# A change to a kernel

A Trainium2 kernel in Tile. Each change is traced through the code before it is run; then its result is given, and at the end why.

## The inputs

From the reference program:

~~~python
D_MODEL = 1024
BATCH = 1
SEQ = 256
DEPTH = 2
HEAD_DIM = 64
BLOCK = 128
WINDOW = 128
A_Q_HEADS = 8
A_KV_HEADS = 2
A_GROUP = A_Q_HEADS // A_KV_HEADS
B_HEADS = 4
B_V_DIM = 2 * HEAD_DIM
D_FF = 2816
RMS_EPS = 1e-6
NEG_INF = -1e30
A_Q_COLS = A_Q_HEADS * HEAD_DIM
A_KV_COLS = A_KV_HEADS * HEAD_DIM
B_QK_COLS = B_HEADS * 2 * HEAD_DIM
B_V_COLS = B_HEADS * B_V_DIM
IN_COLS = A_Q_COLS + 2 * A_KV_COLS + 2 * B_QK_COLS + B_V_COLS
MIX_WIDTH = A_Q_COLS + B_V_COLS
SPLITS = list(np.cumsum([A_Q_COLS, A_KV_COLS, A_KV_COLS, B_QK_COLS, B_QK_COLS]))
kernel_name = "hybrid_swa_sink_diffattn_alibi_macaron"
_drawn_inputs = setup_inputs
def setup_inputs(seed: int = 0) -> dict:
    key = jax.random.key(seed)
    ks = jax.random.split(key, 24)
    f32 = jnp.float32
    def nrm(k, shape, scale):
        return jax.random.normal(k, shape, f32) * scale
    def gain(k, shape):
        return 1.0 + 0.02 * jax.random.normal(k, shape, f32)
    return {
        "x": jax.random.normal(ks[0], (BATCH, SEQ, D_MODEL), f32),
        "ffn1_norm": gain(ks[1], (DEPTH, D_MODEL)),
        "ffn1_w_gate": nrm(ks[2], (DEPTH, D_MODEL, D_FF), D_MODEL ** -0.5),
        "ffn1_w_up": nrm(ks[3], (DEPTH, D_MODEL, D_FF), D_MODEL ** -0.5),
        "ffn1_w_down": nrm(ks[4], (DEPTH, D_FF, D_MODEL), D_FF ** -0.5),
        "mix_norm": gain(ks[5], (DEPTH, D_MODEL)),
        "w_in": nrm(ks[6], (DEPTH, D_MODEL, IN_COLS), D_MODEL ** -0.5),
        "sink": nrm(ks[7], (DEPTH, A_Q_HEADS), 0.5),
        "lam_q1": nrm(ks[8], (DEPTH, HEAD_DIM), 0.1),
        "lam_k1": nrm(ks[9], (DEPTH, HEAD_DIM), 0.1),
        "lam_q2": nrm(ks[10], (DEPTH, HEAD_DIM), 0.1),
        "lam_k2": nrm(ks[11], (DEPTH, HEAD_DIM), 0.1),
        "diff_subln": gain(ks[12], (DEPTH, B_V_DIM)),
        "w_out": nrm(ks[13], (DEPTH, MIX_WIDTH, D_MODEL), MIX_WIDTH ** -0.5),
        "ffn2_norm": gain(ks[14], (DEPTH, D_MODEL)),
        "ffn2_w_gate": nrm(ks[15], (DEPTH, D_MODEL, D_FF), D_MODEL ** -0.5),
        "ffn2_w_up": nrm(ks[16], (DEPTH, D_MODEL, D_FF), D_MODEL ** -0.5),
        "ffn2_w_down": nrm(ks[17], (DEPTH, D_FF, D_MODEL), D_FF ** -0.5),
        "final_norm": gain(ks[18], (D_MODEL,)),
    }
def setup_inputs(seed=0):
    import zlib
    import numpy as np
    out = dict(_drawn_inputs(seed))
    spreads = {}
    factors = {'ffn1_norm': 4.012,
     'sink': 47.0,
     'lam_q1': 2.725,
     'diff_subln': 18.475,
     'ffn2_norm': 5.64,
     'final_norm': 8.422,
     'lam_k2': 4.095}
    for name, (base, spread) in spreads.items():
        noise = np.random.default_rng([zlib.crc32(name.encode()), seed]).standard_normal(out[name].shape)
        drawn = base * np.exp(spread * noise) if base else spread * noise
        out[name] = __import__('jax').numpy.asarray(drawn.astype(out[name].dtype))
    for name, factor in factors.items():
        out[name] = (out[name] * factor).astype(out[name].dtype)
    return out
~~~

## The kernel

This version passes the check below. Lines that stand in the diff are not repeated here, as marked.

~~~python
import math
from contextlib import ExitStack
import concourse.bass as bass
import concourse.tile as tile
from concourse import mybir
from concourse.masks import make_identity
from concourse._compat import with_exitstack
F32 = mybir.dt.float32
F32R = mybir.dt.float32r
AF = mybir.ActivationFunctionType
ALU = mybir.AluOpType
P = 128
D = 1024
S = 256
DEPTH = 2
FF = 2816
KC = D // P
FC = FF // P
HB = 4
EPS = 1e-6
QA, KA, VA, QB, KB, VB = 0, 512, 640, 768, 1280, 1792
BIG = 1e33
# ... lines 23 to 28 stand in the diff
    nc = tc.nc
    pe, act, dve, pool, sp = nc.tensor, nc.scalar, nc.vector, nc.gpsimd, nc.sync
    const = ctx.enter_context(tc.tile_pool(name="const", bufs=1))
# ... lines 32 to 44 stand in the diff
        return tp.tile(list(shape), dt, tag=tag, bufs=bufs, name=nm_(tag))
    f = lambda t: t.bitcast(F32)
# ... lines 47 to 52 stand in the diff
    def plain(w, c0, n, k0=0, kn=None):
        src = rows(w, c0, n, k0, kn)
        kn = src.shape[1]
        return (kn, n, lambda t: [(t, src)])
    def emit_load(i):
        kn, n, moves = specs[i]
# ... lines 59 to 73 stand in the diff
            else:
                views = [(raw.rearrange("p k (s c d) -> p c k s d", s=2, c=2)[:, c, a:b],
                          hi.rearrange("p k (c s d) -> p c k s d", s=2, c=2)[:, c, a:b],
# ... lines 77 to 90 stand in the diff
        def ffn_specs(wg, wu, wd, last):
            for b in range(FC // 2):
                specs.append(plain(wg[l], b * 256, 256))
                specs.append(plain(wu[l], b * 256, 256))
            if not last:
                for j in range(4):
                    for k0 in (0, 8, 16):
                        specs.append(plain(wd[l], j * 256, 256, k0, min(8, FC - k0)))
            else:
                for j in range(2):
                    for k0 in range(0, FC, 4):
# ... lines 102 to 119 stand in the diff
                return [
                    (t[0:64, 0:4], wo[0:256, c].rearrange("(k p) n -> p k n", p=64)),
                    (t[64:128, 0:4], wo[256:512, c].rearrange("(k p) n -> p k n", p=64)),
                    (t[:, 4:8], wo[512:1024, c].rearrange("(k p) n -> p k n", p=P)),
# ... lines 124 to 148 stand in the diff
    pool.iota(dist_i, pattern=[[P, 2], [-1, S]], base=0, channel_multiplier=1)
    distB = const.tile([P, 2, S], F32, name="distB")
    distA = const.tile([P, 2, S], F32, name="distA")
    dflat = distB.rearrange("p a b -> p (a b)")
    aflat = distA.rearrange("p a b -> p (a b)")
    dve.tensor_copy(aflat, dist_i)
    dve.scalar_tensor_tensor(dflat, in0=aflat, scalar=-1.0, in1=aflat, op0=ALU.mult, op1=ALU.max)
    dve.tensor_scalar(aflat, dflat, 128.5, BIG, op0=ALU.is_gt, op1=ALU.mult)
    dve.tensor_tensor(aflat, aflat, dflat, op=ALU.add)
    qscA = const.tile([P, 4], F32, name="qscA")
    qscB = const.tile([P, 4], F32, name="qscB")
    slopeA = [2.0 ** -(h + 1) for h in range(8)]
    slopeB = [2.0 ** -(2 * (h + 1)) for h in range(4)]
    for c in range(4):
        pool.memset(qscA[0:64, c:c + 1], -0.125 / slopeA[c])
        pool.memset(qscA[64:128, c:c + 1], -0.125 / slopeA[c + 4])
        pool.memset(qscB[:, c:c + 1], -0.125 / slopeB[c])
    snk = const.tile([P, DEPTH, 4, 2, 2], F32, name="snk")
    snk_in = const.tile([P, DEPTH * 8], F32, name="snk_in")
    pool.dma_start(snk_in, sink.rearrange("l h -> (l h)").partition_broadcast(P))
    sv = snk_in.rearrange("p (l s c) -> p l c s", l=DEPTH, s=2)
    for t in range(2):
        for l in range(DEPTH):
            pool.tensor_copy(snk[:, l, :, t, :], sv[:, l])
    nsnk = const.tile([P, DEPTH, 4, 2, 2], F32, name="nsnk")
    pool.tensor_scalar(nsnk.rearrange("p a b c d -> p (a b c d)"), snk.rearrange("p a b c d -> p (a b c d)"),
                       -1.0, 0.0, op0=ALU.mult, op1=ALU.add)
    lam_init = [0.8 - 0.6 * math.exp(-0.3 * l) for l in range(DEPTH)]
    lin = const.tile([P, 4, DEPTH * 64], F32, name="lin")
    for i, a in enumerate((lq1, lk1, lq2, lk2)):
        pool.dma_start(lin[:, i], a.rearrange("l d -> (l d)").partition_broadcast(P))
    lsum = const.tile([P, 2, DEPTH], F32, name="lsum")
    lpr = const.tile([P, 2, DEPTH * 64], F32, name="lpr")
    nlam = const.tile([P, DEPTH], F32, name="nlam")
    gsub = const.tile([P, DEPTH], F32, name="gsub")
    def make_lam():
        for i in range(2):
            pool.tensor_tensor(lpr[:, i], lin[:, 2 * i], lin[:, 2 * i + 1], op=ALU.mult)
        dve.tensor_reduce(lsum.rearrange("p a b -> p (a b)"),
                          lpr.rearrange("p a (l d) -> p (a l) d", l=DEPTH), axis=mybir.AxisListType.X, op=ALU.add)
        lex = const.tile([P, 2, DEPTH], F32, name="lex")
        act.activation(lex, lsum, AF.Exp)
        dve.tensor_tensor(nlam, lex[:, 1], lex[:, 0], op=ALU.subtract)
        for l in range(DEPTH):
            dve.tensor_scalar_add(nlam[:, l:l + 1], nlam[:, l:l + 1], -lam_init[l])
            dve.tensor_scalar_mul(gsub[:, l:l + 1], gcol[:, 48 + l:49 + l], 1.0 - lam_init[l])
    xt = const.tile([P, KC, S], F32, name="xt")
    def wide(acc, w, j, xs, kcs, first, last):
        hi, lo = w
        for i, (wk, xk) in enumerate(kcs):
            wh = hi[:, wk, j * P:(j + 1) * P]
            wl = lo[:, wk, j * P:(j + 1) * P]
            xv = xs[xk // 2][:, xk % 2]
            pe.matmul(acc, lhsT=wh, rhs=xv, start=first and i == 0, stop=False)
            pe.matmul(acc[:, 0:S], lhsT=wl, rhs=xv[:, 0:S], start=False, stop=last and i == len(kcs) - 1)
    def both(sl, n=2):
        c = tmp()
        t = tmp()
        act.copy(c[:, :n], sl[:, :n, S:512])
        dve.tensor_tensor(t[:, :n], sl[:, :n, 0:S], c[:, :n], op=ALU.add)
        return t
    def split(dst, src, scale=None):
        act.copy(dst[:, :, 0:S], src)
        dve.tensor_tensor(dst[:, :, S:512], src, f(dst[:, :, 0:S]), op=ALU.subtract)
    def bc(r, n=2):
        return r.unsqueeze(1).to_broadcast([P, n, S])
    class Norm:
        def __init__(self, g0):
            self.g0, self.xs = g0, []
            self.acc = tmp("acc", 2, (P, S))
        def pair(self, j):
            xs = blk()
            for i in range(2):
                g = gcol[:, self.g0 + 2 * j + i:self.g0 + 2 * j + i + 1]
                act.activation(xs[:, i, 0:S], xt[:, 2 * j + i], AF.Identity, scale=g)
                dve.scalar_tensor_tensor(xs[:, i, S:512], in0=xt[:, 2 * j + i], scalar=g, in1=f(xs[:, i, 0:S]),
                                         op0=ALU.mult, op1=ALU.subtract)
# ... lines 226 to 238 stand in the diff
            dve.tensor_scalar(ms, sl[:, 0, 0:2], 1.0 / D, EPS, op0=ALU.mult, op1=ALU.add)
            self.r = tmp("r", 2, (P, 2))
            pool.tensor_tensor(self.r, ms, mhalf[:, 0:2], op=ALU.pow)
            dg = tmp("dg", 1, (P, S))
            for t in range(2):
                dve.tensor_scalar_mul(dg[:, t * P:(t + 1) * P], ident, self.r[:, t:t + 1])
            pe.matmul(sl[:, 1, 0:S], lhsT=ones, rhs=dg, start=True, stop=True)
            self.R = tmp("R", 2, (P, S))
            act.copy(self.R, sl[:, 1, 0:S])
            self.hR = tmp("hR", 2, (P, S))
            act.mul(self.hR, sl[:, 1, 0:S], 0.5)
# ... lines 250 to 272 stand in the diff
        def finish(gs, us):
            g = both(gs)
            dve.tensor_tensor(g, g, bc(norm.R), op=ALU.mult)
            act.activation(g, g, AF.Silu)
            u = both(us)
            dve.tensor_tensor(u, u, g, op=ALU.mult)
            h = blk()
            split(h, u)
            hT.append(h)
        for b in range(FC // 2):
            if b == 0:
                wg = weights()
                wu = weights()
                gs, us = first_groups(norm, (wg, wu))
            else:
                gs = group(norm, weights())
                us = group(norm, weights())
            finish(gs, us)
# ... lines 291 to 347 stand in the diff
                    c = slice(a * 256, a * 256 + 256)
                    dve.tensor_tensor_reduce(out=e[:, t, c], in0=sl[:, t, c], in1=dist[:, t], scale=slopes[a],
# ... lines 350 to 419 stand in the diff
            for hh in range(2):
                for t in range(2):
                    for kc in range(2):
                        pe.transpose(tsl[:, kc, hh * 256 + t * P:hh * 256 + (t + 1) * P],
                                     a_b[2 * hp + hh][:, t, kc * P:(kc + 1) * P], ident)
            aT = blk(F32)
            act.copy(aT[:, 0], tsl[:, 0])
            dve.tensor_copy(aT[:, 1], tsl[:, 1])
            for hh in range(2):
                h = 2 * hp + hh
# ... lines 430 to 448 stand in the diff
            for a in range(2):
                for t in range(2):
                    for kc in range(2):
                        pe.transpose(tsl[:, kc, a * 256 + t * P:a * 256 + (t + 1) * P],
                                     p_a[c][:, t, a * 256 + kc * P:a * 256 + (kc + 1) * P], ident)
# ... lines 454 to 468 stand in the diff
                pe.transpose(tsl[:, h // 2, (h % 2) * 256 + t * P:(h % 2) * 256 + (t + 1) * P],
                             on[:, t, h * P:(h + 1) * P], ident)
        for hp in range(2):
            src = tsl[:, hp].rearrange("p (a n) -> p a n", a=2)
            dst = oT[2 + hp]
            act.activation(dst[:, :, 0:S], src, AF.Copy, scale=gsub[:, l:l + 1])
            dve.scalar_tensor_tensor(dst[:, :, S:512], in0=src, scalar=gsub[:, l:l + 1], in1=f(dst[:, :, 0:S]),
# ... lines 476 to 484 stand in the diff
        for w, s in ((w0, s0), (w1, s1)):
            for i in range(2):
                wide(s[:, i], w, i, oT, ka, True, False)
        for j, w, s in ((0, w0, s0), (1, w1, s1)):
            for i in range(2):
# ... lines 490 to 519 stand in the diff
        sl = slot()
        for c in range(KC):
            pe.transpose(sl[:, c // 4, (c % 4) * P:(c % 4 + 1) * P], xt[:, c, t * P:(t + 1) * P], ident)
        act.copy(xk[t][:, 0], sl[:, 0])
        dve.tensor_copy(xk[t][:, 1], sl[:, 1])
    gf = blk(F32)
    sp.dma_start(gf.rearrange("p a n -> p (a n)"), nf.partition_broadcast(P))
    ss = tmp("fss", 1, (P, 2, 2))
    for j in range(2):
        sl = slot()
        for k0 in range(0, FC, 4):
            hi, lo = weights()
            n = min(4, FC - k0)
            order = [(k, t) for k in range(n) for t in range(2)] if k0 + 4 < FC else [(k, t) for t in range(2) for k in range(n)]
            for k, t in order:
                kk = k0 + k
                hv = hT[kk // 2][:, kk % 2]
                hh, hl = hv[:, t * P:(t + 1) * P], hv[:, S + t * P:S + (t + 1) * P]
                pe.matmul(sl[:, t], lhsT=hh, rhs=hi[:, k], start=kk == 0, stop=False)
                pe.matmul(sl[:, t], lhsT=hl, rhs=hi[:, k], start=False, stop=False)
                pe.matmul(sl[:, t], lhsT=hh, rhs=lo[:, k], start=False, stop=kk == FC - 1)
        for t in range(2):
            dve.scalar_tensor_tensor(xk[t][:, j], in0=sl[:, t], scalar=norm2.hr[:, t:t + 1], in1=xk[t][:, j],
                                     op0=ALU.mult, op1=ALU.add)
            jk = tmp("tmp", 5)
            act.activation(jk.rearrange("p a n -> p (a n)"), xk[t][:, j], AF.Square, accum_out=ss[:, t, j:j + 1])
    rf = tmp("rf", 1, (P, 2))
    for t in range(2):
        dve.tensor_tensor(rf[:, t:t + 1], ss[:, t, 0:1], ss[:, t, 1:2], op=ALU.add)
        dve.tensor_scalar(rf[:, t:t + 1], rf[:, t:t + 1], 1.0 / D, EPS, op0=ALU.mult, op1=ALU.add)
        pool.tensor_tensor(rf[:, t:t + 1], rf[:, t:t + 1], mhalf[:, 0:1], op=ALU.pow)
        ob = blk(F32)
        for j in range(2):
            dve.scalar_tensor_tensor(ob[:, j], in0=xk[t][:, j], scalar=rf[:, t:t + 1], in1=gf[:, j],
                                     op0=ALU.mult, op1=ALU.mult)
            sp.dma_start(out[0, t * P:(t + 1) * P, j * 512:(j + 1) * 512], ob[:, j])
_INS = ["x", "ffn1_norm", "ffn1_w_gate", "ffn1_w_up", "ffn1_w_down", "mix_norm", "w_in", "sink",
        "lam_q1", "lam_k1", "lam_q2", "lam_k2", "diff_subln", "w_out",
        "ffn2_norm", "ffn2_w_gate", "ffn2_w_up", "ffn2_w_down", "final_norm"]
_OUTS = [((1, S, D), "float32")]
def kernel(**inputs):
    import numpy as _np
    import concourse.bacc as _bacc
    import concourse.tile as _tile
    from concourse import mybir as _mybir
    from concourse.bass_utils import run_bass_kernel_spmd as _run
    nc = _bacc.Bacc("TRN2", target_bir_lowering=False, num_devices=1)
    arrays, args = {}, []
    for name in _INS:
        a = _np.ascontiguousarray(inputs[name])
        arrays[f"in_{name}_dram"] = a
        args.append(nc.dram_tensor(f"in_{name}_dram", a.shape, _mybir.dt.from_np(a.dtype), kind="ExternalInput").ap())
    for i, (shape, dtype) in enumerate(_OUTS):
        dt = _mybir.dt.from_np(_np.dtype(dtype))
        args.append(nc.dram_tensor(f"out_{i}_dram", shape, dt, kind="ExternalOutput").ap())
    with _tile.TileContext(nc) as tc:
        trunk(tc, *args)
    r = _run(nc, [arrays], core_ids=[0])
    got = tuple(r.results[0][f"out_{i}_dram"] for i in range(len(_OUTS)))
    return got[0]
~~~

## The check

Each version is built for the chip and then run in the instruction-level simulator with its race detector on. The run must end, and the outputs must be finite and agree with the reference within bounds. A version can fail by a data race, a semaphore race, a deadlock, NaN or inf, wrong values, a read of memory that it has not written, or a refusal by the build. The simulator fills memory that was never written with NaN and refuses most reads of bytes that still belong to an earlier tile. Tile gives a tile its slot at its first write; tiles of one tag take their slots in the order in which the code first writes them, while other ready work may be reordered; a deadlock over slots is found when the kernel is built. The race detector takes semaphore waits and drains, with what follows from them, as order. Queue order serves between TensorE's matmuls and transposes, except in the row-tile case below; on another engine it does not order a compute instruction's write after an earlier compute instruction's read, whatever the distance. It also counts as data races, when nothing orders them, two engines on one PSUM bank and 32-partition quadrant, reads included; two matmuls from different row tiles of one tiling mode into one bank and quadrant; and two Pool instructions in which different Q7 cores both read or both write the same 16 partitions, the cores being counted from each operand's start partition. A wait on an engine's compute instruction covers its earlier compute instructions. Most reads of SBUF or PSUM bytes last written under another tensor's name are refused, padding included.

## Change 1, to the kernel above

~~~diff
--- before.py
+++ after.py
@@ -23,6 +23,7 @@
 LOOK = 2
 N_RAW, N_HI, N_LO = 3, 3, 3
 N_S4 = 18
+N_PS = 3
 @with_exitstack
 def trunk(ctx: ExitStack, tc: tile.TileContext, x, n1, g1, u1, d1, nm, w_in, sink,
           lq1, lk1, lq2, lk2, subln, w_out, n2, g2, u2, d2, nf, out):
@@ -32,13 +33,15 @@
     wp = ctx.enter_context(tc.tile_pool(name="wp", bufs=1))
     s4 = ctx.enter_context(tc.tile_pool(name="s4", bufs=N_S4))
     tp = ctx.enter_context(tc.tile_pool(name="tp", bufs=1))
-    ps = ctx.enter_context(tc.tile_pool(name="ps", bufs=4, space=bass.MemoryType.PSUM))
+    ps = ctx.enter_context(tc.tile_pool(name="ps", bufs=1, space=bass.MemoryType.PSUM))
     uid = [0]
     def nm_(s):
         uid[0] += 1
         return f"{s}_{uid[0]}"
     def slot():
-        return ps.tile([P, 2, 512], F32, tag="ps", name=nm_("ps"))
+        return ps.tile([P, 2, 512], F32, tag="ps", bufs=N_PS, name=nm_("ps"))
+    def bank():
+        return ps.tile([P, 2, S], F32, tag="pb", bufs=8 - 2 * N_PS, name=nm_("pb"))
     def blk(dt=F32R):
         return s4.tile([P, 2, 512], dt, tag="s4", name=nm_("s4"))
     def tmp(tag="tmp", bufs=5, shape=(P, 2, 256), dt=F32):
@@ -47,6 +50,7 @@
     specs = []
     loaded = {}
     paired = set()
+    pooled = set()
     def rows(w, c0, n, k0=0, kn=None):
         kn = (w.shape[0] // P if kn is None else kn)
         return w[k0 * P:(k0 + kn) * P, c0:c0 + n].rearrange("(k p) n -> p k n", p=P)
@@ -59,15 +63,14 @@
         raw = wp.tile([P, kn, n], F32, tag="raw", bufs=N_RAW, name=nm_("raw"))
         hi = wp.tile([P, kn, n], F32R, tag="whi", bufs=N_HI, name=nm_("whi"))
         lo = wp.tile([P, kn, n], F32R, tag="wlo", bufs=N_LO, name=nm_("wlo"))
-        cuts = [0, kn // 2, kn]
-        if i == 0:
-            cuts = [0, 2, 4, 8]
-            for a, b in zip(cuts, cuts[1:]):
-                for dst, src in moves(raw[:, a:b]):
-                    sp.dma_start(dst, src[:, a:b])
-        else:
-            for dst, src in moves(raw):
+        cuts = [0, kn // 2, kn] if i > 1 else [0, 2, 4, 6, 8]
+        for dst, src in moves(raw):
+            if i > 1:
                 sp.dma_start(dst, src)
+            else:
+                for a, b in zip(cuts, cuts[1:]):
+                    sp.dma_start(dst[:, a:b], src[:, a:b])
+                    yield
         for a, b in zip(cuts, cuts[1:]):
             if i not in paired:
                 views = [(raw[:, a:b], hi[:, a:b], lo[:, a:b])]
@@ -77,14 +80,18 @@
                           lo.rearrange("p k (c s d) -> p c k s d", s=2, c=2)[:, c, a:b]) for c in range(2)]
             for r_, h_, l_ in views:
                 act.copy(h_, r_)
-                dve.tensor_tensor(l_, r_, f(h_), op=ALU.subtract)
+                eng = pool if i in pooled and a > 0 else dve
+                eng.tensor_tensor(l_, r_, f(h_), op=ALU.subtract)
+            if i < 2:
+                yield
         loaded[i] = (hi, lo)
     nxt = [0, 0]
     def weights():
         i = nxt[0]
         nxt[0] += 1
         while nxt[1] <= min(i + LOOK, len(specs) - 1):
-            emit_load(nxt[1])
+            for _ in emit_load(nxt[1]):
+                pass
             nxt[1] += 1
         return loaded.pop(i)
     for l in range(DEPTH):
@@ -102,18 +109,17 @@
                         specs.append(plain(wd[l], j * 512, 512, k0, min(4, FC - k0)))
         ffn_specs(g1, u1, d1, False)
         wi = w_in[l]
-        for c0 in (KB, KB + 256, QB, QB + 256):
+        mixed = len(specs)
+        for c0 in (KB, KB + 256, QB, QB + 256, KA):
             specs.append(plain(wi, c0, 256))
         for c in range(2):
             def qa_moves(t, c=c, wi=wi):
                 return [(t[:, :, h * P:(h + 1) * P], rows(wi, QA + h * 256 + c * P, P)) for h in range(2)]
             paired.add(len(specs))
             specs.append((KC, 256, qa_moves))
-        specs.append(plain(wi, KA, 128))
-        for k0, kn in ((0, 3), (3, 3), (6, 2)):
-            def v_moves(t, k0=k0, kn=kn, wi=wi):
-                return [(t[:, :, 0:P], rows(wi, VA, P, k0, kn)), (t[:, :, P:640], rows(wi, VB, 512, k0, kn))]
-            specs.append((kn, 640, v_moves))
+        for k0 in (0, 4):
+            specs.append(plain(wi, VB, 512, k0, 4))
+        pooled.update(range(mixed, len(specs)))
         for j in range(4):
             def o_moves(t, j=j, wo=w_out[l]):
                 c = slice(j * 256, (j + 1) * 256)
@@ -124,25 +130,27 @@
                 ]
             specs.append((8, 256, o_moves))
         ffn_specs(g2, u2, d2, l == DEPTH - 1)
+    NG = 6 * KC + 2
+    grow = const.tile([NG, P], F32, name="grow")
+    for i, g in enumerate((n1, nm, n2)):
+        act.dma_start(grow[i * 16:(i + 1) * 16], g.rearrange("l (k p) -> (l k) p", p=P))
+    act.dma_start(grow[48:50], subln)
     xin = [blk(F32) for _ in range(2)]
-    for h in range(2):
-        for t in range(2):
-            sp.dma_start(xin[t][:, h], x[0, t * P:(t + 1) * P, h * 512:(h + 1) * 512])
-    emit_load(0)
-    nxt[1] = 1
+    xin = [xin[j // 2][:, j % 2].rearrange("p (t d) -> p t d", t=2) for j in range(4)]
+    early = [emit_load(0), emit_load(1)]
+    for j in range(4):
+        sp.dma_start(xin[j], x[0].rearrange("(t p) d -> p t d", p=P)[:, :, j * 256:(j + 1) * 256])
+        for e in early:
+            next(e)
+    nxt[1] = 2
     ident = const.tile([P, P], F32, name="ident")
     make_identity(nc, ident)
     ones = const.tile([P, P], F32, name="ones")
     pool.memset(ones, 1.0)
     mhalf = const.tile([P, 8], F32, name="mhalf")
     pool.memset(mhalf, -0.5)
-    NG = 6 * KC + 2
-    grow = const.tile([NG, P], F32, name="grow")
-    for i, g in enumerate((n1, nm, n2)):
-        pool.dma_start(grow[i * 16:(i + 1) * 16], g.rearrange("l (k p) -> (l k) p", p=P))
-    pool.dma_start(grow[48:50], subln)
     gcol = const.tile([P, NG], F32, name="gcol")
-    gsl = slot()
+    gsl = bank()
     pe.transpose(gsl[:, 0, 0:NG], grow, ident[:NG, :NG])
     dve.tensor_copy(gcol, gsl[:, 0, 0:NG])
     dist_i = const.tile([P, 512], mybir.dt.int32, name="dist_i")
@@ -226,13 +234,13 @@
             self.xs.append(xs)
             sq = tmp("sq", 2)
             act.activation(sq, xt[:, 2 * j:2 * j + 2], AF.Square)
+            eng = dve if j == 3 else pool
             if j == 0:
-                pool.tensor_tensor(self.acc, sq[:, 0], sq[:, 1], op=ALU.add)
+                eng.tensor_tensor(self.acc, sq[:, 0], sq[:, 1], op=ALU.add)
             else:
-                pool.tensor_tensor(self.acc, self.acc, sq[:, 0], op=ALU.add)
-                pool.tensor_tensor(self.acc, self.acc, sq[:, 1], op=ALU.add)
-        def stats(self):
-            sl = slot()
+                eng.tensor_tensor(sq[:, 0], sq[:, 0], sq[:, 1], op=ALU.add)
+                eng.tensor_tensor(self.acc, self.acc, sq[:, 0], op=ALU.add)
+        def stats(self, sl):
             for t in range(2):
                 pe.matmul(sl[:, 0, t:t + 1], lhsT=self.acc[:, t * P:(t + 1) * P], rhs=ones[:, 0:1], start=True, stop=True)
             ms = tmp("ms", 2, (P, 2))
@@ -250,23 +258,33 @@
             self.hr = tmp("hr", 2, (P, 2))
             dve.tensor_scalar_mul(self.hr, self.r, 0.5)
     KALL = [(k, k) for k in range(KC)]
-    def first_groups(norm, ws, tail=6):
-        sls = []
-        for w in ws:
-            sl = slot()
-            for j in range(2):
-                wide(sl[:, j], w, j, norm.xs, KALL[:tail], True, False)
-            sls.append(sl)
-        norm.xs_last()
-        norm.stats()
-        for w, sl in zip(ws, sls):
-            for j in range(2):
-                wide(sl[:, j], w, j, norm.xs, KALL[tail:], False, True)
+    def narrow(acc, w, j, xs, kcs, first, last):
+        hi, lo = w
+        for i, (wk, xk) in enumerate(kcs):
+            wh = hi[:, wk, j * P:(j + 1) * P]
+            wl = lo[:, wk, j * P:(j + 1) * P]
+            xv = xs[xk // 2][:, xk % 2]
+            pe.matmul(acc, lhsT=wh, rhs=xv[:, 0:S], start=first and i == 0 and j == 0, stop=False)
+            pe.matmul(acc, lhsT=wh, rhs=xv[:, S:512], start=False, stop=False)
+            pe.matmul(acc, lhsT=wl, rhs=xv[:, 0:S], start=False, stop=last and i == len(kcs) - 1 and j == 1)
+    def first_groups(norm, ws, new=None, mm=None):
+        new, mm = new or slot, mm or wide
+        sls = [new() for _ in ws]
+        for k in range(0, KC, 2):
+            for w, sl in zip(ws, sls):
+                for j in range(2):
+                    mm(sl[:, j], w, j, norm.xs, KALL[k:k + 2], k == 0, k == KC - 2)
+        norm.stats(slot() if new is bank else bank())
         return sls
-    def group(norm, w, n=2):
+    def group(norm, w):
         sl = slot()
-        for j in range(n):
+        for j in range(2):
             wide(sl[:, j], w, j, norm.xs, KALL, True, True)
+        return sl
+    def ngroup(norm, w):
+        sl = bank()
+        for j in range(2):
+            narrow(sl[:, j], w, j, norm.xs, KALL, True, True)
         return sl
     def ffn_up(norm):
         hT = []
@@ -291,57 +309,57 @@
         return hT
     def ffn_down(norm, hT, nxt_norm):
         for j in range(4):
-            sl = slot()
+            sl = slot() if j < 3 else bank()
             for k0 in (0, 8, 16):
                 w = weights()
                 n = min(8, FC - k0)
                 for i in range(2):
-                    wide(sl[:, i], w, i, hT, [(k, k0 + k) for k in range(n)], k0 == 0, k0 == 16)
-            t = both(sl)
-            dve.tensor_tensor(t, t, bc(norm.hR), op=ALU.mult)
+                    (wide if j < 3 else narrow)(sl[:, i], w, i, hT, [(k, k0 + k) for k in range(n)], k0 == 0, k0 == 16)
+            if j < 3:
+                t = both(sl)
+                dve.tensor_tensor(t, t, bc(norm.hR), op=ALU.mult)
+            else:
+                t = tmp()
+                dve.tensor_tensor(t, sl, bc(norm.hR), op=ALU.mult)
             xj = xt[:, 2 * j:2 * j + 2]
             dve.tensor_tensor(xj, xj, t, op=ALU.add)
-            nxt_norm.take(j)
-    class Lazy(Norm):
-        def take(self, j):
-            self.pair(j)
-        def xs_last(self):
-            pass
+            nxt_norm.pair(j)
     def mix(l, norm, nxt_norm):
         kbs = {}
-        def kblock():
-            out_ = blk()
-            pool.memset(f(out_)[0:64, :, 256:512], 0.0)
-            pool.memset(f(out_)[64:128, :, 0:256], 0.0)
-            return out_
-        def k_finish(sl, n, names):
-            t = both(sl, n)
-            dve.tensor_tensor(t[:, :n], t[:, :n], bc(norm.R, n), op=ALU.mult)
+        den_b = tmp("den_b", 1, (P, HB, 4))
+        def k_finish(t, n, names):
+            kh, kl = blk(), blk()
+            for kt in (kh, kl):
+                pool.memset(f(kt)[0:64, :n, 256:512], 0.0)
+                pool.memset(f(kt)[64:128, :n, 0:256], 0.0)
+            for a in range(2):
+                pp = slice(a * 64, a * 64 + 64)
+                cc = slice(a * 256, a * 256 + 256)
+                act.copy(kh[pp, :n, cc], t[pp, :n])
+                dve.tensor_tensor(kl[pp, :n, cc], t[pp, :n], f(kh[pp, :n, cc]), op=ALU.subtract)
             for i in range(n):
-                kb = kblock()
-                for a in range(2):
-                    pp = slice(a * 64, a * 64 + 64)
-                    cc = slice(a * 256, a * 256 + 256)
-                    act.copy(kb[pp, 0, cc], t[pp, i])
-                    dve.tensor_tensor(kb[pp, 1, cc], t[pp, i], f(kb[pp, 0, cc]), op=ALU.subtract)
-                kbs[names[i]] = kb
+                kbs[names[i]] = (kh[:, i], kl[:, i])
+        def rmul(sl):
+            t = tmp()
+            dve.tensor_tensor(t, sl, bc(norm.R), op=ALU.mult)
+            return t
         def q_finish(sl, sc):
-            t = both(sl)
+            t = tmp()
             q = tp.tile([P, 2, 512], F32R, tag="q", bufs=3, name=nm_("q"))
             for i in range(2):
-                dve.scalar_tensor_tensor(t[:, i], in0=t[:, i], scalar=sc[i], in1=norm.R, op0=ALU.mult, op1=ALU.mult)
+                dve.scalar_tensor_tensor(t[:, i], in0=sl[:, i], scalar=sc[i], in1=norm.R, op0=ALU.mult, op1=ALU.mult)
             split(q, t)
             return [q[:, 0], q[:, 1]]
-        def scores(q, kb, dist, slopes, init):
+        def scores(q, kb, dist, slopes, init, den):
+            kh, kl = kb
             sl = slot()
             for t in range(2):
                 qh, ql = q[:, t * P:(t + 1) * P], q[:, S + t * P:S + (t + 1) * P]
-                pe.matmul(sl[:, t], lhsT=qh, rhs=kb[:, 0], start=True, stop=False)
-                pe.matmul(sl[:, t], lhsT=ql, rhs=kb[:, 0], start=False, stop=False)
-                pe.matmul(sl[:, t], lhsT=qh, rhs=kb[:, 1], start=False, stop=True)
+                pe.matmul(sl[:, t], lhsT=qh, rhs=kh, start=True, stop=False)
+                pe.matmul(sl[:, t], lhsT=ql, rhs=kh, start=False, stop=False)
+                pe.matmul(sl[:, t], lhsT=qh, rhs=kl, start=False, stop=True)
             e = blk(F32)
             negm = tmp("negm", 4, (P, 4))
-            den = tmp("den", 4, (P, 4))
             for t in range(2):
                 for a in range(2):
                     n = 2 * t + a
@@ -350,70 +368,65 @@
                                              scalar=init[n], op0=ALU.add, op1=ALU.min, accum_out=negm[:, n:n + 1])
                     act.activation(e[:, t, c], e[:, t, c], AF.Exp, scale=-1.0, bias=negm[:, n:n + 1],
                                    accum_out=den[:, n:n + 1])
-            return e, den, negm
+            return e, negm
         def soft_b(h, q):
-            e, den, _ = scores(q, kbs["b", h], distB, [slopeB[h]] * 2, [3e38] * 4)
-            r = tmp("rc", 4, (P, 4))
-            dve.reciprocal(r, den)
-            for t in range(2):
-                dve.tensor_scalar(e[:, t, 256:512], e[:, t, 256:512], r[:, 2 * t + 1:2 * t + 2], nlam[:, l:l + 1],
-                                  op0=ALU.mult, op1=ALU.mult)
-                dve.scalar_tensor_tensor(e[:, t, 0:256], in0=e[:, t, 0:256], scalar=r[:, 2 * t:2 * t + 1],
-                                         in1=e[:, t, 256:512], op0=ALU.mult, op1=ALU.add)
+            den = den_b[:, h]
+            e, _ = scores(q, kbs["b", h], distB, [slopeB[h]] * 2, [3e38] * 4, den)
+            d2 = den.rearrange("p (t a) -> p a t", a=2)
+            r = tmp("rc", 4, (P, 2))
+            dve.reciprocal(r, d2[:, 1])
+            dve.scalar_tensor_tensor(r, in0=r, scalar=nlam[:, l:l + 1], in1=d2[:, 0], op0=ALU.mult, op1=ALU.mult)
+            for t in range(2):
+                dve.scalar_tensor_tensor(e[:, t, 0:256], in0=e[:, t, 256:512], scalar=r[:, t:t + 1],
+                                         in1=e[:, t, 0:256], op0=ALU.mult, op1=ALU.add)
             return e
         def soft_a(c, q):
             ns = nsnk[:, l, c].rearrange("p t s -> p (t s)")
-            e, den, negm = scores(q, kbs["a"], distA, [slopeA[c], slopeA[c + 4]], [ns[:, n:n + 1] for n in range(4)])
+            den = tmp("den", 4, (P, 4))
+            e, negm = scores(q, kbs["a"], distA, [slopeA[c], slopeA[c + 4]], [ns[:, n:n + 1] for n in range(4)], den)
             es = tmp("es", 4, (P, 4))
             dve.tensor_tensor(es, negm, snk[:, l, c].rearrange("p t s -> p (t s)"), op=ALU.add)
             act.activation(es, es, AF.Exp)
             dve.tensor_tensor(den, den, es, op=ALU.add)
-            r = tmp("rc", 4, (P, 4))
-            dve.reciprocal(r, den)
+            dve.reciprocal(den, den)
             for t in range(2):
                 for a in range(2):
                     cc = slice(a * 256, a * 256 + 256)
-                    dve.tensor_scalar_mul(e[:, t, cc], e[:, t, cc], r[:, 2 * t + a:2 * t + a + 1])
+                    dve.tensor_scalar_mul(e[:, t, cc], e[:, t, cc], den[:, 2 * t + a:2 * t + a + 1])
             return e
-        wk0, wk1 = weights(), weights()
-        s0, s1 = first_groups(norm, (wk0, wk1))
-        k_finish(s0, 2, [("b", 0), ("b", 1)])
-        k_finish(s1, 2, [("b", 2), ("b", 3)])
-        q0 = q_finish(group(norm, weights()), [qscB[:, 0:1], qscB[:, 1:2]])
-        sB1 = group(norm, weights())
+        s0, s1 = first_groups(norm, (weights(), weights()), bank, narrow)
+        k_finish(rmul(s0), 2, [("b", 0), ("b", 1)])
+        k_finish(rmul(s1), 2, [("b", 2), ("b", 3)])
+        q0 = q_finish(ngroup(norm, weights()), [qscB[:, 0:1], qscB[:, 1:2]])
+        q1 = q_finish(ngroup(norm, weights()), [qscB[:, 2:3], qscB[:, 3:4]])
         a_b = [soft_b(0, q0[0]), soft_b(1, q0[1])]
-        q1 = q_finish(sB1, [qscB[:, 2:3], qscB[:, 3:4]])
-        sA0 = group(norm, weights())
+        tkv = rmul(ngroup(norm, weights()))
+        k_finish(tkv, 1, ["a"])
+        vsl = bank()
+        vA = tmp("vA", 1, (P, 2, P))
+        for kc in range(2):
+            pe.transpose(vsl[:, kc, 0:P], tkv[:, 1, kc * P:(kc + 1) * P], ident)
+        act.copy(vA, vsl[:, :, 0:P])
         a_b += [soft_b(2, q1[0]), soft_b(3, q1[1])]
-        qA0 = q_finish(sA0, [qscA[:, 0:1], qscA[:, 1:2]])
-        sA1 = group(norm, weights())
-        wka = weights()
-        slk = slot()
-        wide(slk[:, 0], wka, 0, norm.xs, KALL, True, True)
-        k_finish(slk, 1, ["a"])
-        qA1 = q_finish(sA1, [qscA[:, 2:3], qscA[:, 3:4]])
-        vsl = [slot(), slot()]
-        v = [tp.tile([P, 640], F32, tag="v", bufs=2, name=nm_("v")) for _ in range(2)]
-        p_a = []
-        for k0, kn in ((0, 3), (3, 3), (6, 2)):
+        qA0 = q_finish(ngroup(norm, weights()), [qscA[:, 0:1], qscA[:, 1:2]])
+        qA1 = q_finish(ngroup(norm, weights()), [qscA[:, 2:3], qscA[:, 3:4]])
+        p_a = [soft_a(0, qA0[0]), soft_a(1, qA0[1])]
+        vsl = slot()
+        vB = tp.tile([P, 2, 512], F32, tag="v", bufs=1, name=nm_("v"))
+        for k0 in (0, 4):
             hi, lo = weights()
-            for k in range(kn):
+            for k in range(4):
                 kk = k0 + k
                 xv = norm.xs[kk // 2][:, kk % 2]
                 for t in range(2):
                     xh, xl = xv[:, t * P:(t + 1) * P], xv[:, S + t * P:S + (t + 1) * P]
-                    for c in range(2):
-                        o = vsl[t][:, c, 0:320]
-                        cc = slice(c * 320, c * 320 + 320)
-                        pe.matmul(o, lhsT=xh, rhs=hi[:, k, cc], start=kk == 0, stop=False)
-                        pe.matmul(o, lhsT=xl, rhs=hi[:, k, cc], start=False, stop=False)
-                        pe.matmul(o, lhsT=xh, rhs=lo[:, k, cc], start=False, stop=kk == KC - 1)
+                    pe.matmul(vsl[:, t], lhsT=xh, rhs=hi[:, k], start=kk == 0, stop=False)
+                    pe.matmul(vsl[:, t], lhsT=xl, rhs=hi[:, k], start=False, stop=False)
+                    pe.matmul(vsl[:, t], lhsT=xh, rhs=lo[:, k], start=False, stop=kk == KC - 1)
             if k0 == 0:
-                p_a += [soft_a(0, qA0[0]), soft_a(1, qA0[1])]
-            if k0 == 3:
                 p_a += [soft_a(2, qA1[0]), soft_a(3, qA1[1])]
         for t in range(2):
-            act.activation(v[t].rearrange("p (c n) -> p c n", c=2), vsl[t][:, :, 0:320], AF.Copy, scale=norm.r[:, t:t + 1])
+            act.activation(vB[:, t], vsl[:, t], AF.Copy, scale=norm.r[:, t:t + 1])
         osl = slot()
         for hp in range(2):
             tsl = slot()
@@ -430,19 +443,22 @@
                 for t in range(2):
                     for kc in range(2):
                         pe.matmul(osl[:, t, h * P:(h + 1) * P], lhsT=aT[:, kc, hh * 256 + t * P:hh * 256 + (t + 1) * P],
-                                  rhs=v[kc][:, P + h * P:P + (h + 1) * P], start=kc == 0, stop=kc == 1)
-        ss = tmp("ss", 1, (P, 8))
-        for t in range(2):
-            for h in range(HB):
+                                  rhs=vB[:, kc, h * P:(h + 1) * P], start=kc == 0, stop=kc == 1)
+        ss = tmp("ss", 1, (P, 2, HB))
+        for h in range(HB):
+            for t in range(2):
                 j_ = tmp("junk", 2, (P, P))
-                act.activation(j_, osl[:, t, h * P:(h + 1) * P], AF.Square, accum_out=ss[:, t * HB + h:t * HB + h + 1])
-        dve.tensor_scalar(ss, ss, 1.0 / P, EPS, op0=ALU.mult, op1=ALU.add)
-        rb = tmp("rb", 1, (P, 8))
-        pool.tensor_tensor(rb, ss, mhalf, op=ALU.pow)
+                act.activation(j_, osl[:, t, h * P:(h + 1) * P], AF.Square, accum_out=ss[:, t, h:h + 1])
+        d1 = den_b.rearrange("p h (t a) -> p a t h", a=2)[:, 0]
+        dd = tmp("dd", 1, (P, 2, HB))
+        dve.scalar_tensor_tensor(dd, in0=d1, scalar=EPS, in1=d1, op0=ALU.mult, op1=ALU.mult)
+        dve.scalar_tensor_tensor(ss, in0=ss, scalar=1.0 / P, in1=dd, op0=ALU.mult, op1=ALU.add)
+        rb = tmp("rb", 1, (P, 2, HB))
+        pool.tensor_tensor(rb.rearrange("p t h -> p (t h)"), ss.rearrange("p t h -> p (t h)"), mhalf, op=ALU.pow)
         on = blk(F32)
         for t in range(2):
             dve.tensor_tensor(on[:, t].rearrange("p (h d) -> p h d", h=HB), osl[:, t].rearrange("p (h d) -> p h d", h=HB),
-                              rb[:, t * HB:(t + 1) * HB].unsqueeze(2).to_broadcast([P, HB, P]), op=ALU.mult)
+                              rb[:, t].unsqueeze(2).to_broadcast([P, HB, P]), op=ALU.mult)
         oT = [blk() for _ in range(4)]
         for c in range(4):
             tsl = slot()
@@ -454,15 +470,15 @@
             pT = blk(F32)
             act.copy(pT[:, 0], tsl[:, 0])
             dve.tensor_copy(pT[:, 1], tsl[:, 1])
-            sl = slot()
+            sl = bank().rearrange("p a n -> p (a n)")
             for kc in range(2):
-                pe.matmul(sl[:, 0], lhsT=v[kc][:, 0:P], rhs=pT[:, kc], start=kc == 0, stop=kc == 1)
+                pe.matmul(sl, lhsT=vA[:, kc], rhs=pT[:, kc], start=kc == 0, stop=kc == 1)
             o = oT[c // 2][:, c % 2]
             for a in range(2):
                 pp = slice(a * 64, a * 64 + 64)
                 cc = slice(a * 256, a * 256 + 256)
-                act.copy(o[pp, 0:S], sl[pp, 0, cc])
-                dve.tensor_tensor(o[pp, S:512], sl[pp, 0, cc], f(o[pp, 0:S]), op=ALU.subtract)
+                act.copy(o[pp, 0:S], sl[pp, cc])
+                dve.tensor_tensor(o[pp, S:512], sl[pp, cc], f(o[pp, 0:S]), op=ALU.subtract)
         tsl = slot()
         for h in range(HB):
             for t in range(2):
@@ -476,9 +492,10 @@
                                      op0=ALU.mult, op1=ALU.subtract)
         def out_finish(j, sl):
             xj = xt[:, 2 * j:2 * j + 2]
-            dve.tensor_tensor(xj, xj, sl[:, :, S:512], op=ALU.add)
+            if j < 3:
+                dve.tensor_tensor(xj, xj, sl[:, :, S:512], op=ALU.add)
             dve.tensor_tensor(xj, xj, sl[:, :, 0:S], op=ALU.add)
-            nxt_norm.take(j)
+            nxt_norm.pair(j)
         ka, kb_ = KALL[:4], KALL[4:]
         w0, w1 = weights(), weights()
         s0, s1 = slot(), slot()
@@ -490,30 +507,34 @@
                 wide(s[:, i], w, i, oT, kb_, False, True)
             out_finish(j, s)
         for j in (2, 3):
-            w, s = weights(), slot()
+            w, s = weights(), slot() if j < 3 else bank()
             for i in range(2):
-                wide(s[:, i], w, i, oT, KALL, True, True)
+                (wide if j < 3 else narrow)(s[:, i], w, i, oT, KALL, True, True)
             out_finish(j, s)
-    norm = Lazy(0)
+    norm = Norm(0)
     for j in range(4):
-        sl = slot()
+        sl = bank()
         for i in range(2):
             for t in range(2):
-                c = 2 * j + i
-                pe.transpose(sl[:, i, t * P:(t + 1) * P], xin[t][:, c // 4, (c % 4) * P:(c % 4 + 1) * P], ident)
-        act.copy(xt[:, 2 * j:2 * j + 2], sl[:, :, 0:S])
+                pe.transpose(sl[:, i, t * P:(t + 1) * P], xin[j][:, t, i * P:(i + 1) * P], ident)
+        act.copy(xt[:, 2 * j:2 * j + 2], sl)
         norm.pair(j)
+        for e in early:
+            next(e)
+    for e in early:
+        for _ in e:
+            pass
     for l in range(DEPTH):
         hT = ffn_up(norm)
-        norm_m = Lazy(16 + l * 8)
+        norm_m = Norm(16 + l * 8)
         ffn_down(norm, hT, norm_m)
         if l == 0:
             make_lam()
-        norm2 = Lazy(32 + l * 8)
+        norm2 = Norm(32 + l * 8)
         mix(l, norm_m, norm2)
         hT = ffn_up(norm2)
         if l < DEPTH - 1:
-            norm = Lazy((l + 1) * 8)
+            norm = Norm((l + 1) * 8)
             ffn_down(norm2, hT, norm)
     xk = [blk(F32) for _ in range(2)]
     for t in range(2):
~~~

### Trace

1. The hunks in order.
- `N_PS = 3`; pool `ps` gets `bufs=1`, with tag "ps" (3 × two banks) and a new tag "pb" (`8 - 2 * N_PS` = 2, one bank each).
- `pooled` set; `emit_load` becomes a generator, with four chunks for loads 0 and 1; Pool takes some low-part subtractions.
- The mix weight specs are reordered: KA is 256 wide, VB is two loads of [P,4,512].
- `grow` is loaded earlier, from the ACT queue; `xin` becomes four [P,2,256] views.
- `Norm.pair` moves its last sums to DVE; `stats(sl)` takes its PSUM tile.
- `narrow`, `ngroup` and a new `first_groups`; `ffn_down` j=3 and output j=3 use a bank.
- `mix`: K as `kh, kl`, q read straight from PSUM, `den_b`, `soft_b` unnormalised, `vA`/`vB`, RMS with `dd`.
- Start-up drives `early`; `Lazy`, `take` and `xs_last` go.

2. PSUM space. A slot is 2·512·4 = 4096 B, two banks; a bank is 2·256·4 = 2048 B, one bank. 3·2 + 2·1 = 8 banks, exactly the eight that the PSUM page gives. It fits.

3. Generator. For i = 0, 1 `cuts` is [0,2,4,6,8] and `plain` has one move, so there are 4 load yields and 4 conversion yields. The x loop calls `next(e)` four times: DMAs of k 0:2, 2:4, 4:6, 6:8, stopping at the fourth yield. In the norm loop j=0 resumes, leaves the DMA loop and converts 0:2; j=3 converts 6:8 and yields. The final `for _ in e` reaches `loaded[i] = (hi, lo)`. No `next` meets StopIteration. `nxt[1] = 2`, so the first `weights()` emits load 2 only, and pops 0. Other loads run whole under `for _ in emit_load(nxt[1])`. Every raw chunk that is read has been loaded.

4. Are the weights consumed in spec order? Specs: KB, KB+256, QB, QB+256, KA, two paired QA, VB k0=0, VB k0=4. Code: two in `first_groups`, `q0`, `q1`, `tkv`, `qA0`, `qA1`, two in the vB loop, then output. Equal. KA with 256 columns covers 512..767, which is K then V. VB+512 = 2304 = `IN_COLS`.

5. Written bits in `narrow`. Both halves j share one bank. `start=first and i == 0 and j == 0` issues one start per bank. The PSUM page says that the Trainium skill's `first_mm` clears the bits of the whole 2 KiB bank on the written quadrants, and that a matmul without it overwrites where a bit is clear. In `ngroup` j=0 runs 24 matmuls on columns 0:256, then j=1's first finds 256:512 clear and overwrites. In mix `first_groups`, k=0 does j=0 with start, then j=1 without; k=2,4,6 accumulate. In `ffn_down` j=3, k0=0 starts at i=0; k0=8 and 16 do not start. Had each j started, the interleaving at k=2 would still be safe, but at k=0 the second start would have erased j=0's bits; the condition `j == 0` closes that.

6. `wide` in the new `first_groups`: slots give each j its own bank, start at k=0, stop at k=6. Sound.

7. `stats` in one bank: matmuls write columns 0 and 1; DVE reads them into `ms`; Pool, then DVE make `dg`; only then does PE write `sl[:, 1, 0:S]`. The data chain orders PE after DVE's read, and ACT reads after PE. A start there clears bits, not the two statistics, which are already read.

8. Could the tags deadlock? In mix, `s0, s1` fill both banks before R exists. `rmul` needs `norm.R`, whose `stats` takes `slot()` because `new is bank`. In FFN two slots are held and `stats` takes a bank. Neither waits on itself. Later, `vsl` holds one slot while soft_a scores use two; `osl` with `tsl` needs two or three. `s0, s1` of the output come when `osl` is consumed. No cycle.

9. s4 count (18). Mix: xs 4, `kh, kl` of B 4 = 8; e 2 = 10; `kh, kl` of A 2 = 12; e 2 = 14; B's K freed = 10; p_a up to 14. Then xs and A's K are freed; 8 + aT, on, oT 4, pT stays below 18. `q` has 3: the fourth waits for q0, read by soft_b earlier. `tmp` with 5: tkv is used before later q temporaries force reuse.

10. Weight lookahead: `weights()` twice emits load i+3 before load i's matmuls. Those matmuls do not need load i+3, and other ready work may go ahead, so `whi`/`wlo` release.

11. Pool subtraction: `eng.tensor_tensor(l_, r_, f(h_))` has all operands in SBUF, full 128 partitions, so core k serves the same partitions throughout. No PSUM operand. The output dtype F32R is the same as on DVE; the Trainium skill does not say otherwise of GpSimd. The paired view is [P,4,2,64], three free dims. Pool memsets in `k_finish` start at 0 and 64, each partition by the same core among these memsets.

12. K tiles: memset covers `[0:64, :n, 256:512]` and `[64:128, :n, 0:256]`, and the copies cover the complements. For n=1 only index 0 is read, so unwritten index 1 never reaches a matmul.

13. V: `tkv[:, 1]` is V^T already times R; two transposes give [token, 128]; `act.copy(vA, vsl[:, :, 0:P])` reads just the written columns. `vB` takes `norm.r` per token. Both are F32 as before, with F32 pT and aT. `sl` as [P,512] is one bank; `pp`, `cc` indices match.

14. `soft_b`: n = 2t+a, so `d2[:, 1]` is den1. r = nlam·den0/den1, e0 + r·e1 = den0·(p0 + nlam·p1). RMS then needs EPS·den0²: `dd = (d1*EPS)*d1`, with `d1` in [p,t,h] order as `ss`. ss/128 + dd is den0²·(mean + EPS), so `rb` cancels den0. den0 is between 1 and 256, so there is no overflow. All 16 entries of `den_b` are written before `d1` is read. `soft_a` inverts den in place; the sink term or the row maximum keeps it at least about 1.

15. x path: xin[j][:, t, i·128:] is feature block 2j+i, written to `sl[:, i, t·128:]`, then `xt[:, 2j:2j+2]`. Right. `Norm.pair` sums both squares for j = 0..3 into acc. `q_finish`, `rmul`, `ffn_down` j=3 and `out_finish` j=3 read complete sums with one PSUM input; skipping the S:512 add is right for a bank.

16. SBUF bytes: wp 73728, s4 73728, large tp tags 39936, const about 19576, small tags about 0.9 KB: near 208 KB against about 212,800. Growth: v goes from 5120 to 4096 and vA adds 1024, net zero; `den_b` and `dd` add about 100 B. It fits.

17. No remaining call of `take`, `xs_last`, `Lazy` or `group(..., n)` is printed. Weighing: the riskiest access is the unstarted first write of j=1 in a shared bank, closed by `first and i == 0 and j == 0` with the bank-wide clear; next are the two-bank tag, closed by `slot() if new is bank else bank()`, and the Pool subtraction. No fault was found; the forecast is a pass.

Verdict before the run: it passes the check (chance of passing: 85 in 100).

### Result

The version passed the check.

## Why change 1 passed

A near version deadlocked:

~~~text
DeadlockException: Deadlock detected!
Tile pb_239_1977 (needed by I-1978, InstMatmult from kernel.py::246) is waiting for a slot of tag 'pb' of pool 'ps' (bufs=2); all of that tag's slots are held by pb_237_1879, pb_238_1880.
Tile whi_259_2082 (needed by I-2086, InstTensorCopy from kernel.py::82) is waiting for a slot of tag 'whi' of pool 'wp' (bufs=3); all of that tag's slots are held by whi_232_1864, whi_235_1872, whi_253_2019.
Tile raw_295_2379 (needed by I-2382, InstDMACopy from kernel.py::69) is waiting for a slot of tag 'raw' of pool 'wp' (bufs=3); all of that tag's slots are held by raw_258_2081, raw_272_2193, raw_289_2316.
[cut]
~~~

From that version to this one:

~~~diff
--- before.py
+++ after.py
@@ -241,6 +241,5 @@
                 eng.tensor_tensor(sq[:, 0], sq[:, 0], sq[:, 1], op=ALU.add)
                 eng.tensor_tensor(self.acc, self.acc, sq[:, 0], op=ALU.add)
-        def stats(self):
-            sl = bank()
+        def stats(self, sl):
             for t in range(2):
                 pe.matmul(sl[:, 0, t:t + 1], lhsT=self.acc[:, t * P:(t + 1) * P], rhs=ones[:, 0:1], start=True, stop=True)
@@ -266,7 +265,7 @@
             wl = lo[:, wk, j * P:(j + 1) * P]
             xv = xs[xk // 2][:, xk % 2]
-            pe.matmul(acc, lhsT=wh, rhs=xv[:, 0:S], start=first and i == 0, stop=False)
+            pe.matmul(acc, lhsT=wh, rhs=xv[:, 0:S], start=first and i == 0 and j == 0, stop=False)
             pe.matmul(acc, lhsT=wh, rhs=xv[:, S:512], start=False, stop=False)
-            pe.matmul(acc, lhsT=wl, rhs=xv[:, 0:S], start=False, stop=last and i == len(kcs) - 1)
+            pe.matmul(acc, lhsT=wl, rhs=xv[:, 0:S], start=False, stop=last and i == len(kcs) - 1 and j == 1)
     def first_groups(norm, ws, new=None, mm=None):
         new, mm = new or slot, mm or wide
@@ -276,5 +275,5 @@
                 for j in range(2):
                     mm(sl[:, j], w, j, norm.xs, KALL[k:k + 2], k == 0, k == KC - 2)
-        norm.stats()
+        norm.stats(slot() if new is bank else bank())
         return sls
     def group(norm, w):
~~~

In mix, `first_groups(norm, (weights(), weights()), bank, narrow)` gives both "pb" buffers (`8 - 2 * N_PS` = 2) to `s0` and `s1`. They are released only by `k_finish(rmul(s0), ...)` and the same for `s1`, and `rmul` multiplies by `norm.R`, which `stats` computes. So `stats` must not need a third "pb" tile. `norm.stats(slot() if new is bank else bank())` gives it a "ps" slot there, while the FFN calls, whose groups hold slots, use a bank.

The near version had `sl = bank()` inside `stats`. Its message says that pb_239_1977, needed by an InstMatmult at kernel.py::246, waits while pb_237_1879 and pb_238_1880 hold the tag. Counted from the printed hunk header, that line is the first matmul of `stats`; the holders are `s0` and `s1`, since `nm_` numbers tiles in the order of the code and only `sls = [new() for _ in ws]` followed by `stats` names three "pb" tiles in a row (237, 238, 239). The `whi` and `raw` entries are likely loads stalled behind this. The rule, a tag with no free slot, is in the message. No program was built.

The same diff guards a second risk: without `and j == 0`, the second start would clear the bits of j=0 in the shared bank. By the PSUM page the next matmul of j=0 would then overwrite its sum (not run).

On a chip. No chip run of this version is shown, and a pass in the simulator leaves that open.

The trace in hindsight. Step 8 decided it: both banks are full before R exists, and `stats` takes a slot.

Step 5 is false in "the interleaving at k=2 would still be safe". With a start for each j, the start of j=1 at k=0 clears the bits of j=0 across the bank, so the first matmul of j=0 at k=2 overwrites the k=0 partial sum. The printed line avoids this through `first and i == 0 and j == 0`, so the verdict stands.

The pass settles the weight-slot release of step 10, which is checked at the build, and for the simulator the Pool subtraction's F32R output in step 11. Step 10 rested on ready work going ahead.

To carry over. When a change lets accumulators fill a small PSUM tag, check that what releases them does not need another tile of that tag; when two groups are open at once in one bank and quadrant, check that only the first matmul issued there starts.
